# A change to a kernel

A Trainium2 kernel in Tile. Each change is traced through the code before it is run; then its result is given, and at the end why.

## The inputs

From the reference program:

~~~python
D_MODEL = 1024
BATCH = 1
SEQ = 512
DEPTH = 1
HEAD_DIM = 64
A_HEADS = 6
A_BRANCHES = ((128, 1), (512, 4), (2048, 16))
B_HEADS = 4
B_KEY_DIM = 32
B_VAL_DIM = 64
B_GATE_RANK = 16
B_GATE_TAU = 16.0
B_CHUNK = 16
C_HEADS = 6
C_BLOCK = 256
C_TOPK = 3
C_QCHUNK = 16
REL_BUCKETS = 32
REL_MAX_DIST = 2048
D_FF = 4 * D_MODEL
EPS = 1e-6
NEG_INF = -1e30
A_WIDTH = A_HEADS * HEAD_DIM
B_QK = B_HEADS * B_KEY_DIM
B_WIDTH = B_HEADS * B_VAL_DIM
C_WIDTH = C_HEADS * HEAD_DIM
MIX_WIDTH = A_WIDTH + B_WIDTH + C_WIDTH
IN_SIZES = (A_WIDTH, A_WIDTH, A_WIDTH, B_QK, B_QK, B_WIDTH, B_WIDTH, B_GATE_RANK, C_WIDTH, C_WIDTH, C_WIDTH)
IN_WIDTH = sum(IN_SIZES)
kernel_name = "hybrid_dilated_gla_moba_block"
_drawn_inputs = setup_inputs
def setup_inputs(seed: int = 0) -> dict:
    key = jax.random.key(seed)
    ks = jax.random.split(key, 14)
    f32 = jnp.float32
    nrm = lambda k, shape, s: (jax.random.normal(k, shape, f32) * s)
    return {
        "x": nrm(ks[0], (BATCH, SEQ, D_MODEL), 1.0),
        "norm1_w": 1.0 + nrm(ks[1], (DEPTH, D_MODEL), 0.02),
        "w_in": nrm(ks[2], (DEPTH, D_MODEL, IN_WIDTH), D_MODEL ** -0.5),
        "gla_w_a2": nrm(ks[3], (DEPTH, B_GATE_RANK, B_QK), B_GATE_RANK ** -0.5),
        "gla_b_a": nrm(ks[4], (DEPTH, B_QK), 0.1),
        "gla_norm_w": 1.0 + nrm(ks[5], (DEPTH, B_WIDTH), 0.02),
        "w_out": nrm(ks[6], (DEPTH, MIX_WIDTH, D_MODEL), MIX_WIDTH ** -0.5),
        "norm2_w": 1.0 + nrm(ks[7], (DEPTH, D_MODEL), 0.02),
        "w_ff1": nrm(ks[8], (DEPTH, D_MODEL, D_FF), D_MODEL ** -0.5),
        "w_ff2": nrm(ks[9], (DEPTH, D_FF, D_MODEL), D_FF ** -0.5),
        "rel_bias": nrm(ks[10], (REL_BUCKETS, A_HEADS + C_HEADS), 0.2),
        "final_norm_w": 1.0 + nrm(ks[11], (D_MODEL,), 0.02),
    }
def setup_inputs(seed=0):
    import zlib
    import numpy as np
    out = dict(_drawn_inputs(seed))
    spreads = {}
    factors = {'norm1_w': 3.58,
     'gla_b_a': 4.015,
     'gla_norm_w': 8.0,
     'norm2_w': 10.307,
     'final_norm_w': 8.026,
     'rel_bias': 3.944}
    for name, (base, spread) in spreads.items():
        noise = np.random.default_rng([zlib.crc32(name.encode()), seed]).standard_normal(out[name].shape)
        drawn = base * np.exp(spread * noise) if base else spread * noise
        out[name] = __import__('jax').numpy.asarray(drawn.astype(out[name].dtype))
    for name, factor in factors.items():
        out[name] = (out[name] * factor).astype(out[name].dtype)
    return out
~~~

## The kernel

This version passes the check below. Parts that the changes do not touch are left out, as marked.

~~~python
import math
from contextlib import ExitStack
import numpy as np
import concourse.bass as bass
import concourse.tile as tile
from concourse import mybir
from concourse._compat import with_exitstack
F32 = mybir.dt.float32
F32R = mybir.dt.float32r
I32 = mybir.dt.int32
AF = mybir.ActivationFunctionType
OP = mybir.AluOpType
AX = mybir.AxisListType
S = 512
D = 1024
KT = D // 128
NT = S // 128
NB = S // 128
EPS = 1e-6
BIG = 1e30
LEVELS = (64, 32, 16, 8, 4, 2, 1)
KBS = ((2,), (1, 3), (0,))
KO = (0, 1, 3, 4, 2, 5, 6, 7)
TAU = 1.0 / 16.0
LC, LT, LW, LN, WARM = 1.0, 0.5, 1.0, 0.0, 9
BIGS, SLOTS, WPAIRS, SCRATCH = 43, 22, 5, 2048
NC = 5
# ... lines 28 to 38 stand in the diff
    def __init__(self, eng, method, args, kw):
        self.eng, self.method, self.args, self.kw = eng, method, args, kw
        self.out = args[0]
        self.part = 128 if method == "dma_start" else args[0].shape[0]
        outs = [args[0]]
        inner = [a for a in list(args[1:]) + [v for k, v in kw.items() if k != "accum_out"] if isinstance(a, bass.AP)]
        if kw.get("accum_op") is not None:
            inner.append(args[0])
        if kw.get("accum_out") is not None:
            outs.append(kw["accum_out"])
        if method == "tensor_tensor_reduce":
            outs.append(inner.pop())
        self.outs = [part_name(o) for o in outs]
        self.ins = [part_name(a) for a in inner]
        n = 1
        for c in args[0].shape[1:]:
            n *= c
        if eng == "tensor":
            wide, long = inner[-1].dtype == F32, max(n, 250) / 2400
            if method != "matmul":
                self.cost = 0.109
            elif wide and inner[-1].shape[0] == 32:
                self.cost = 0.061
            elif wide:
                self.cost = n / 1200 if args[0].shape[0] == 64 else 0.002 + max(n / 600, 0.21)
            else:
                self.cost = 0.0135 + long
        elif eng == "scalar":
            few = sum(a.shape[-1] == 1 and n > 4 for a in inner) + ("accum_out" in kw)
            self.cost = 0.09 + n / 1200 + 0.093 * few
        elif eng == "vector":
# ... lines 70 to 73 left out
            rate = 2.1 if method == "tensor_tensor_scan" or method == "copy_predicated" and args[0].shape[-1] < 4 else rate
            self.cost = 0.075 + n * rate / 1000 + 0.06 * sum(a.shape[-1] == 1 and n > 4 for a in inner)
        elif eng == "gpsimd":
            self.cost = 0.15 + n * (0.9 if method == "memset" else 2.1) / 1000
        if method == "dma_start":
            self.cost = 0.06 if eng != "gpsimd" else 1.0 if "accum_op" in kw else 0.6
            self.size = 4 * n * args[0].shape[0] * (2 if "accum_op" in kw else 1)
# ... lines 81 to 89 left out
PE, ACT, DVE, POOL, SP = (Engine(n) for n in ("tensor", "scalar", "vector", "gpsimd", "sync"))
class Plan:
    LAT = 0.12
    def __init__(self, nc, resources):
        self.nc = nc
        self.part = dict(scalar=128, vector=128)
        self.clock = dict(tensor=0.0, scalar=0.0, vector=0.0, gpsimd=0.0, sync=0.0, dge=0.0, dma=0.0)
        self.ready = {}
        self.done = {}
        self.free = {k: [0.0] * n for k, n in resources.items()}
        self.streams = []
        self.now = 0.0
    def spawn(self, gen, prio=0):
        self.streams.append(dict(gen=gen, prio=prio, item=None, at=self.now, sent=None, n=len(self.streams)))
    def fire(self, key, t=None):
        self.done[key] = self.now if t is None else t
    def give(self, res):
        self.free[res].append(self.now)
    def start(self, op, at):
        shift = 0.12 * (op.eng in self.part and min(op.part, self.part[op.eng]) < 128)
        return max([self.clock[op.eng] + shift, at] + [self.ready.get(n, 0.0) for n in op.ins])
    def issue(self, op, at):
# ... lines 112 to 116 left out
        if op.method == "dma_start":
            self.clock["dge"] = max(self.clock["dge"], t) + 0.47
            self.clock["dma"] = max(self.clock["dma"], self.clock["dge"] + 0.65) + op.size / 360e3 * (1 + 0.3 * ("turn" in op.outs[0] + op.ins[0]))
            end = self.clock["dma"] + (ZL if op.outs[0][:2] == "zt" else 3.0 if op.outs[0][:2] == "wl" else 0.9 if op.eng != "gpsimd" or "accum_op" in op.kw else PL)
        for n in op.outs:
            self.ready[n] = max(self.ready.get(n, 0.0), end + self.LAT)
        return end
    def best(self, st):
        def end(o):
            return self.start(o, st["at"]) + o.cost + st["item"].late.get(o.eng, 0.0)
        return min(st["item"].ops, key=end) if isinstance(st["item"], Any) else st["item"]
    def run(self):
        while self.streams:
            cand, moved = None, False
            for st in list(self.streams):
                while True:
                    if st["item"] is None:
                        try:
                            moved = True
                            self.now = st["sent"] if st["sent"] is not None else st["at"]
# ... lines 137 to 141 left out
                    if isinstance(it, tuple):
# ... lines 143 to 145 left out
                        elif kind == "wait":
# ... lines 147 to 156 left out
                        continue
# ... lines 158 to 160 left out
                    if cand is None or (t, st["prio"], st["n"]) < cand[:3]:
                        cand = (t, st["prio"], st["n"], st, o)
                    break
            if cand is None:
                if moved:
                    continue
# ... lines 167 to 169 left out
            t, _, _, st, o = cand
# ... lines 171 to 175 left out
def hybrid_block_kernel(ctx: ExitStack, tc: tile.TileContext, x0_d, xT_d, x_d, w0_d, wv_d, wqk_d, w1_d, w2_d,
# ... lines 177 to 184 left out
    BANKS = dict(mm=2, s=2, pt=2, o=1, g=1)
    plan = Plan(nc, dict(BANKS, raw=3, w=WPAIRS, big=BIGS, raw1=9, raw2=8, part=5, lev=4, cnt=1, few=1))
    spawn, fire, give = plan.spawn, plan.fire, plan.give
    late = dict(copy=LC, tt=LT)
    def slot(name, dt=F32, shape=(128, 512)):
        return sp.tile(list(shape), dt, name=name, tag="slot", bufs=SLOTS)
    def big(name, dt=F32, shape=(128, 1024)):
        return wp.tile(list(shape), dt, name=name, tag="big", bufs=BIGS)
    def small(name, shape):
        return sp.tile(list(shape), F32, name=name, tag="small_" + "_".join(map(str, shape)), bufs=16 if shape[1] <= 2 else 8 if shape[1] == 4 else 3)
    def bank(tag, name):
        return ps.tile([128, 512], F32, name=name, tag=tag, bufs=BANKS[tag])
    def f32(ap):
        return ap.bitcast(F32)
    def copy(out, src):
        return Any(ACT.activation(out, src, AF.Copy), DVE.tensor_copy(out, src), late=dict(vector=late["copy"]))
    def tt(out, a, b, op, dve=None):
        return Any(DVE.tensor_tensor(out, a, b, op=op), POOL.tensor_tensor(out, a, b, op=op),
                   late=dict(vector=late["tt"] if dve is None else dve))
# ... lines 204 to 226 left out
    for _ in range(2):
# ... lines 228 to 234 left out
    for _ in range(8):
# ... lines 236 to 240 left out
    def piece(key, src, n=1024):
        pieces.append((key, src, n))
    def fetch():
        for key, src, n in pieces[1:]:
# ... lines 245 to 256 left out
            raw = raws[key] = big("wraw")
            yield SP.dma_start(raw[:, :n], src)
            fire(("raw", key))
    def parts(key, src, n=1024, dram=None):
# ... lines 261 to 263 left out
        hi = big("wh", F32R)
        lo = big("wl", F32R)
# ... lines 266 to 281 left out
        yield POOL.dma_start(lo, dram, accum_op=OP.add)
# ... lines 283 to 287 left out
    def cut():
        for key, src, n in pieces:
            if key[0] in ("x", "x3"):
                continue
            yield ("wait", ("raw", key))
# ... lines 293 to 342 left out
    def sums1(u):
# ... lines 344 to 352 left out
        if u < 2:
            yield ("wait", ("yr", 2, 1) if u == 0 else ("yr", 1, 1))
# ... lines 355 to 364 left out
        yield DVE.tensor_tensor(a21, a11, a21, op=OP.add)
        fire(("B1", u, 4))
        yield DVE.tensor_tensor(a11, s1, a11, op=OP.add)
        fire(("B1", u, 2))
        yield ("wait", ("cut1", u, 3))
        yield DVE.tensor_tensor(a12, a12, a11, op=OP.add)
# ... lines 371 to 375 left out
        for _ in range((0, 0, 1, 1, 1, 1, 1)[n] if u == 0 else (0, 0, 1, 0, 1, 2, 1)[n]):
            give("big")
        for _ in range((0, 0, 1, 1, 1, 1, 1)[n] if u == 0 else (0, 0, 0, 0, 1, 2, 1)[n]):
            give("raw1")
    quads = {}
    def fetch2():
        yield ("wait", ("cut1", 1, 3))
        for c in range(1, NC):
            last = c == NC - 1
            B[c] = {}
            for ns, q in (((0,), (0, 0)), ((4, 2) if last else (4, 2, 6), (1, 1)), ((1,), (1, 0)), ((6,), (1, 1)), ((3,), (0, 1)), ((5,), (1, 1))):
                if ns == (6,) and not last:
                    continue
                ts = []
# ... lines 390 to 402 left out
    def sums2(c, ns):
        def added(ts, q):
            for ip in range(2):
                yield POOL.dma_start(ts[ip], w2_d[c, q[0], q[1], ip], accum_op=OP.add)
        ts = B[c][ns[0]]
# ... lines 408 to 446 left out
        for ip in range(2):
# ... lines 448 to 451 left out
        for ip in range(2):
# ... lines 453 to 458 left out
        for ip in range(2):
# ... lines 460 to 463 left out
        for ip in range(2):
# ... lines 465 to 468 left out
    B = {}
# ... lines 470 to 497 left out
    def scaled_x(k):
        if k == 0:
# ... lines 500 to 505 left out
            yield ("wait", ("wh", ("0", 0)))
# ... lines 507 to 516 left out
        yield ACT.activation(xh[k], xT[k], AF.Copy, scale=nw[:, 0, k:k + 1])
# ... lines 518 to 525 left out
        yield DVE.tensor_tensor(ssx, ssx, sq, op=OP.add)
        fire(("ssx", k))
    def newton(y, m, t):
        yield DVE.tensor_tensor(t, y, y, op=OP.mult)
        yield DVE.scalar_tensor_tensor(t, t, -0.5, m, op0=OP.mult, op1=OP.mult)
        yield DVE.scalar_tensor_tensor(y, t, 1.5, y, op0=OP.add, op1=OP.mult)
    def rsqrt(y, m, t):
        yield ACT.activation(y, m, AF.Ln)
        yield ACT.activation(y, y, AF.Exp, scale=-0.5)
# ... lines 535 to 545 left out
        yield POOL.dma_start(gw, bass.AP(tensor=gw_d.tensor, offset=gw_d.offset, ap=[[0, 128], [1, 256]]))
# ... lines 547 to 568 left out
        yield DVE.tensor_tensor(dl, diag, f32(dh), op=OP.subtract)
# ... lines 570 to 573 left out
        yield [PE.matmul(rps, ones, d, start=(d is dh), stop=(d is dl)) for d in (dh, dl)]
# ... lines 575 to 605 left out
    hs = [{} for _ in range(NC)]
    def halves(c, f):
        j, ip, i = f // 4, f // 2 % 2, f % 2
        if (j, ip) not in hs[c]:
# ... lines 610 to 614 left out
    def mix_out(k, src, res, p=None):
# ... lines 616 to 633 left out
    def first():
        for k in range(KT):
            yield ("wait", ("xh", k) if k else "xh00")
            yield ("wait", ("wh", ("0", k)))
            wh, wl = loaded.pop(("0", k))
# ... lines 639 to 653 left out
    def gla():
# ... lines 655 to 672 left out
        yield PE.matmul(zps, wa2, alT, start=True, stop=True)
        ab = slot("ab")
        la = slot("la")
        yield ACT.activation(ab, zps, AF.Abs, bias=bav)
        yield DVE.tensor_scalar(la, zps, bav, 0.0, op0=OP.add, op1=OP.min)
# ... lines 678 to 680 left out
        yield DVE.tensor_tensor(kB, acc_k, R, op=OP.mult)
# ... lines 682 to 685 left out
        yield ACT.activation(ab, ab, AF.Exp, scale=-1.0)
        yield ACT.activation(ab, ab, AF.Ln, bias=1.0)
        yield DVE.tensor_tensor(la, la, ab, op=OP.subtract)
        b = slot("b")
        yield DVE.tensor_tensor_scan(b, smask, la, 0.0, op0=OP.mult, op1=OP.add)
        fire("b")
        attn = []
        for _ in range(2):
# ... lines 694 to 701 left out
        for l0 in range(0, len(LEVELS), 2):
# ... lines 703 to 718 left out
            if len(pair) == 1:
# ... lines 720 to 726 left out
                ops += [PE.matmul(up, kend[:, n * 128:(n + 1) * 128], vB[n // 2][:, n % 2, :], start=(n % 2 == 0), stop=True,
                                  skip_group_check=True) for n, up in enumerate(ups)]
# ... lines 729 to 770 left out
        for _ in range(3):
# ... lines 772 to 816 left out
        yield ACT.activation(ek, ek, AF.Exp, scale=TAU)
        yield DVE.tensor_tensor(ek, kB, ek, op=OP.mult)
# ... lines 819 to 821 left out
        yield ACT.activation(eq, b, AF.Exp, scale=TAU)
        yield DVE.tensor_tensor(eq, qB, eq, op=OP.mult)
        qk = slot("qk")
        yield DVE.tensor_tensor(qk, qB, kB, op=OP.mult)
# ... lines 826 to 840 left out
    def attention(e):
# ... lines 842 to 846 left out
        for p in range(6):
# ... lines 848 to 884 left out
            for kbs in KBS:
# ... lines 886 to 888 left out
                pt = bank("pt", "ptp")
# ... lines 890 to 899 left out
    def values():
        for ps_ in ((0, 1), (2, 3), (4, 5)):
# ... lines 902 to 914 left out
            for p, po in zip(ps_, pos):
# ... lines 916 to 923 left out
                for kbs in () if p in XP else KBS:
                    th = [st.pop(("th", p, e, kbs))[0] for e in range(2)]
                    n = 0
                    for kb in kbs:
                        w_ = slice(n, n + 512 - 128 * kb)
                        n = w_.stop
                        for e in range(2):
# ... lines 931 to 933 left out
                            ops.append(PE.matmul(po[rows, 128 * kb:], v, th[e][:, w_], start=(kb == 2), stop=(kb == 0),
                                                 skip_group_check=True))
# ... lines 936 to 945 left out
        yield ACT.activation(P, P, AF.Exp, bias=mn, scale=-1.0, accum_out=z[:, key[2]:key[2] + 1])
# ... lines 947 to 963 left out
    def moved(p, e, P):
# ... lines 965 to 973 left out
        both = ("turned", p) in plan.done
# ... lines 975 to 1001 left out
    def dense(acc, w, ah, al, first, last, ks=range(8), cols=slice(0, 512), k0=0):
        wh, wl = w
        ks = list(ks)
        for i, k in enumerate(ks):
            w_ = slice((k0 + i) * 128, (k0 + i + 1) * 128)
            yield [PE.matmul(acc, ww[:, w_], xx[:, cols], start=(first and i + j == 0),
                             stop=(last and i == len(ks) - 1 and j == 2))
                   for j, (ww, xx) in enumerate(((wh, ah[k]), (wh, al[k]), (wl, ah[k])))]
    def v_out(g, t, acc):
        n = 512 if g else 256
        v = vS[g, t] = vT[(g, t - t % 2) if g else (0, 0)][:, t % (2 if g else 4)]
        yield ACT.activation(v, acc[:, :n], AF.Copy, scale=rstd[:, t:t + 1])
        fire(("v", g, t))
        if not g:
            sg, rg = (x[:, t % 2] for x in gates[t // 2])
            yield ACT.activation(rg, acc[:, n:], AF.Copy, scale=nrstd[:, t:t + 1])
        give("mm")
# ... lines 1019 to 1021 left out
        yield [DVE.tensor_scalar(sg, rg, 80.0, None, op0=OP.min), DVE.tensor_tensor(rg, rg, gw, op=OP.mult)]
# ... lines 1023 to 1025 left out
    def v_proj(g):
        if not gates:
            gates.extend(tuple(slot(x, shape=(128, 2, 256)) for x in ("sg", "rg")) for _ in range(2))
        hl = []
        for c in range(4):
            yield ("wait", ("w", ("v", g, c)))
            hl.append(loaded.pop(("v", g, c)))
        for t in range(NT):
            yield ("take", "mm")
            acc = bank("mm", "vps")
            ts = slice(t * 128, (t + 1) * 128)
            for k in range(KT):
                wh, wl = hl[k // 2]
                w_ = slice((k % 2) * 512, (k % 2) * 512 + 512)
                yield [PE.matmul(acc, xx[:, ts], ww[:, w_], start=(k + j == 0), stop=(k == 7 and j == 2))
                       for j, (xx, ww) in enumerate(((xh[k], wh), (xl[k], wh), (xh[k], wl)))]
# ... lines 1042 to 1051 left out
            if t % (2 if g else 4) == 0:
                yield ("take", "big")
                vT[g, t] = big("v", shape=(128, 2, 512) if g else (128, 4, 256))
                if t:
                    fire("vT")
            spawn(v_out(g, t, acc), 0.5)
    def q_out(p, acc):
        yield ("wait", "R")
        tq = slot("tq")
        rv = bass.AP(tensor=acc.tensor, offset=acc.offset + 127, ap=[acc.ap[0], [128, NB], [-1, 128]])
        yield DVE.tensor_tensor(tq.rearrange("p (n l) -> p n l", l=128), rv,
                                Rn8.rearrange("p (n l) -> p n l", l=128), op=OP.mult)
        give("mm")
# ... lines 1065 to 1070 left out
        yield DVE.tensor_tensor(q2[0][64:128], tq[0:64], f32(q2[0][0:64]), op=OP.subtract)
        yield DVE.tensor_tensor(q2[1][0:64], tq[64:128], f32(q2[1][64:128]), op=OP.subtract)
        fire(("q", p))
    def k_out(p, acc):
        tk = slot("tk")
        yield DVE.tensor_tensor(tk, acc, R, op=OP.mult)
        give("mm")
# ... lines 1078 to 1087 left out
        yield DVE.tensor_tensor(kl[0][0:64], tk[0:64], f32(k2[0][0:64]), op=OP.subtract)
        yield DVE.tensor_tensor(kl[1][64:128], tk[64:128], f32(k2[1][64:128]), op=OP.subtract)
# ... lines 1090 to 1092 left out
    klz = [big("klz", F32R, (128, 2, 512)) for _ in range(3)]
    klz = [[k[:, e] for e in range(2)] for k in klz]
    for _ in range(3):
        plan.free["big"].pop()
    def qk_proj(p):
        for i, out in enumerate((q_out, k_out)):
            yield ("wait", ("w", ("qk", p, i)))
            yield ("take", "mm")
            acc = bank("mm", "qkps")
            yield from dense(acc, loaded.pop(("qk", p, i)), xh, xl, True, True)
            give_w()
            spawn(out(p, acc), 0.5)
    gates = []
    def gate(i):
# ... lines 1107 to 1109 left out
        y, d = (slot(x, shape=(128, 2, 256)) for x in ("y", "d"))
        yield ACT.activation(sg, sg, AF.Exp)
        yield ACT.activation(y, sg, AF.Ln, bias=1.0)
        yield ACT.activation(y, y, AF.Exp, scale=-1.0)
        yield [DVE.scalar_tensor_tensor(d, sg, 1.0, y, op0=OP.add, op1=OP.mult),
               DVE.scalar_tensor_tensor(d, d, -2.0, y, op0=OP.add, op1=OP.mult),
               DVE.tensor_tensor(rg, d, rg, op=OP.mult)]
        G.append(rg.rearrange("p t c -> p (t c)"))
# ... lines 1118 to 1120 left out
    yq = {}
    ssq = {}
    def square_sum(t, half):
        q = small("ssq", (128, 1))
        yield ACT.activation(slot("junk"), x3[t, half], AF.Square, accum_out=q)
        if t in ssq:
            yield DVE.scalar_tensor_tensor(ssq[t], q, 1.0 / D, ssq[t], op0=OP.mult, op1=OP.add)
            fire(("ssq", t))
        else:
            ssq[t] = small("m", (128, 1))
            yield DVE.tensor_scalar(ssq[t], q, 1.0 / D, EPS, op0=OP.mult, op1=OP.add)
    def inv_rms(t):
# ... lines 1133 to 1137 left out
        yield DVE.scalar_tensor_tensor(tmp, y, m, y, op0=OP.mult, op1=OP.mult)
        yield DVE.scalar_tensor_tensor(y, tmp, -3.0, y, op0=OP.add, op1=OP.mult)
        st["inv", t] = y
    def x2_out(t, half):
        both = t in ssq
        yield from square_sum(t, half)
        if both:
# ... lines 1145 to 1147 left out
            y0 = [slot("y0") for _ in range(2)]
            yield [DVE.scalar_tensor_tensor(y0[hf], x3[t, hf], y, st["nw2"][:, hf * 512:hf * 512 + 512], op0=OP.mult, op1=OP.mult)
                   for hf in range(2)]
            scaled.append(t)
            if len(scaled) == NT:
                give("big")
            for hf in range(2):
                spawn(y_out(t, hf, y0[hf]), 0)
    def load_nw():
        yield ("wait", ("values", 4))
        yield ("take", "big")
        st["nw2"] = t = big("nw2")
        yield SP.dma_start(t, bass.AP(tensor=nw2_d.tensor, offset=nw2_d.offset, ap=[[0, 128], [1, 1024]]))
        yield ACT.activation(t, t, AF.Copy, scale=-0.5)
        nc.scalar.preload_act_table_set("abs_reciprocal_sqrt_and_small")
        plan.clock["scalar"] += 1.3
        fire("nw2")
    scaled = []
    def y_out(t, half, y0):
        r = (("pt", "pt"), ("o", "g"))[t % 2][half]
        yield ("take", r)
        pt = bank(r, "yps")
# ... lines 1170 to 1206 stand in the diff
                yield ("wait", ("y", t, half))
            U[n] = yq[half, j][:2]
            fire(("U", n))
        yield ("wait", ("yq", 1, 0))
        for q in ((0, 0, 1), (3, 1, 1), (5, 1, 0)):
            spawn(whole(*q), 2)
        for t in range(2):
            yield ("wait", ("yr", t, 0))
        r11, r12, r21, r22 = (yq[q][-1] for q in ((0, 1), (0, 0), (1, 1), (1, 0)))
        yield ("take", "big")
        t1 = big("yt", shape=(128, 4, 256))
        yield DVE.tensor_tensor(t1, r12, r11, op=OP.subtract)
        give("big")
        yield from split(1, t1)
        for t in range(2):
            yield ("wait", ("yr", t, 1))
        yield DVE.tensor_tensor(t1, r22, t1, op=OP.subtract)
        yield from split(2, t1)
        yield DVE.tensor_tensor(r22, r12, r22, op=OP.subtract)
        give("big")
        yield from split(4, r22)
        give("big")
        yield DVE.tensor_tensor(r21, r21, t1, op=OP.subtract)
# ... lines 1230 to 1233 left out
    def square(h, key):
        yield Any(ACT.activation(h, h, AF.Square), DVE.tensor_tensor(h, h, h, op=OP.mult), late=dict(vector=1.0))
        fire(("hq", *key))
    def a_parts(c):
        def new(name, dt=F32):
            return slot(name, dt, (128, 2, 256))
        def split(n, src, sign=1):
            for ip in range(2):
                yield ("take", "part")
                hi, lo = new("Ah", F32R), new("Al", F32R)
                if sign > 0:
                    yield ACT.activation(hi, src[ip], AF.Copy)
                    yield DVE.tensor_tensor(lo, src[ip], f32(hi), op=OP.subtract)
                else:
                    yield ACT.activation(hi, src[ip], AF.Copy, scale=-1.0)
                    yield DVE.scalar_tensor_tensor(lo, src[ip], -1.0, f32(hi), op0=OP.mult, op1=OP.subtract)
                A[c, n, ip] = (hi, lo)
                fire(("A", c, n, ip))
        def quad(j, half):
            return [hs[c][j, ip][:, half] for ip in range(2)]
# ... lines 1254 to 1260 left out
        def ready(j, half):
            for ip in range(2):
                if c:
                    yield ("wait", ("hq", c, j, ip, half))
# ... lines 1265 to 1283 left out
        s3 = yield from made("s3", q00, q01, OP.subtract)
# ... lines 1285 to 1297 left out
        s1 = yield from made("s1", q01, q11, OP.subtract if c else OP.add)
        s2 = yield from made("s2", s1, q00, OP.subtract)
# ... lines 1300 to 1305 left out
        if not c:
            yield from split(1, q10)
            s4 = yield from made("s4", q10, s2, OP.subtract)
        else:
# ... lines 1310 to 1312 left out
            for ip in range(2):
                yield DVE.scalar_tensor_tensor(s4[ip], q10[ip], -1.0, s2[ip], op0=OP.mult, op1=OP.subtract)
# ... lines 1315 to 1321 left out
    def tag(c, b):
        return (dict(X="mm", Y="s", W="s") if not c else dict(X="s", Y="mm", W="pt") if c < NC - 1 else dict(X="s", Y="pt", W="mm"))[b]
    def add(c, i, q, accs, cols=(slice(0, 512),)):
        n, b_, _, targets = products(c)[i]
        for blk, half, sign in targets:
            t = 2 * blk + q
            if not c:
                yield ("wait", ("x3", t, half))
            if c == NC - 1 and n != 5:
                yield ("prio", 1.3 + i + 2 * (n == 4))
            if c and n == 0:
                yield ("take", tag(c, "Y"))
                bks[c]["Y", q] = [bank(tag(c, "Y"), "f2Y")]
                yield ACT.activation(bks[c]["Y", q][0], accs[0], AF.Copy)
                continue
            for acc, cs in zip(accs, cols):
                a, x = acc[:, :cs.stop - cs.start], x3[t, half][:, cs]
                yield DVE.tensor_tensor(x, a, x, op=OP.add) if sign > 0 else DVE.tensor_tensor(x, x, a, op=OP.subtract)
            if c in (0, NC - 1) and not any((blk, half) == g[:2] for p in products(c)[i + 1:] for g in p[3]):
                if not c:
                    spawn(x2_out(t, half), 0)
                else:
                    spawn(square_sum(t, half), 0)
                    spawn(weighted(t, half), 9)
        if not any(p[1] == b_ and not p[2] for p in products(c)[i + 1:]):
            give(tag(c, b_))
        fire(("add", c, b_, q))
    def tail(bk):
        ys = {}
        def total(t, acc, cs=slice(0, 512)):
            yield DVE.tensor_tensor(x3[t, 1][:, cs], x3[t, 1][:, cs], acc, op=OP.subtract)
        def squares(t, cs=slice(0, 512)):
            q = st["q", t] = small("ssq", (128, 1))
            yield ACT.activation(slot("junk")[:, cs], x3[t, 1][:, cs], AF.Square, accum_out=q)
        def mean(t):
            yield DVE.scalar_tensor_tensor(ssq[t], st.pop(("q", t)), 1.0 / D, ssq[t], op0=OP.mult, op1=OP.add)
# ... lines 1358 to 1360 left out
        def root(t):
            y, tmp = ys[t], small("tmp", (128, 1))
            yield DVE.scalar_tensor_tensor(tmp, y, ssq[t], y, op0=OP.mult, op1=OP.mult)
            yield DVE.scalar_tensor_tensor(y, tmp, -3.0, y, op0=OP.add, op1=OP.mult)
        def rows(t):
            return slice(t * 128, (t + 1) * 128)
        def second(t, cs=slice(0, 512), src=None):
            n, fs = cs.stop - cs.start, slice(512 + cs.start, 512 + cs.stop)
            of = slot("of")[:, :n]
            x_, f_ = (x3[t, 1][:, cs], fw[:, fs]) if src is None else (src, st["fwn"])
            yield DVE.scalar_tensor_tensor(of, x_, ys[t], f_, op0=OP.mult, op1=OP.mult)
            yield SP.dma_start(out_d[rows(t), fs], of)
        def first_half(t, eng, dma=SP):
            xw = st.pop(("xw", t))
            yield (ACT.activation(xw, xw, AF.Copy, scale=ys[t]) if eng is ACT else
                   eng.tensor_scalar(xw, xw, ys[t], None, op0=OP.mult))
            yield dma.dma_start(out_d[rows(t), :512], xw)
        c, one, two = NC - 1, slice(0, 256), slice(256, 512)
        yield ("wait", ("sum", c, 3, 0, 0))
        X = [bk["X", q][0] for q in range(2)]
        yield from total(2, X[0])
        fire(("add", c, "X", 0))
# ... lines 1383 to 1387 left out
        yield from total(3, X[1])
        yield from total(1, X[1][:, two], two)
        fire(("add", c, "X", 1))
        yield from squares(3)
        yield ("wait", "f2V")
        V = bk["X", 1][1][:, one]
        yield ACT.activation(V, x3[1, 1][:, two], AF.Copy, scale=-1.0)
# ... lines 1395 to 1401 left out
        yield from total(0, X[0])
# ... lines 1403 to 1408 left out
        yield from total(1, X[1][:, one], one)
# ... lines 1410 to 1417 left out
        yield ACT.activation(slot("junk")[:, one], V, AF.Square, scale=D ** -0.5, accum_out=q)
        yield DVE.tensor_tensor(ssq[1], q, ssq[1], op=OP.add)
        yield from estimate(1)
        yield from root(1)
        yield from second(1, two, V)
        yield ("wait", ("xw", 0))
        yield from first_half(0, ACT)
        yield ("wait", ("xw", 1))
        yield from first_half(1, ACT, ACT)
        yield from second(1, one)
    def weighted(t, half):
        yield ("wait", "fw")
        yield ("wait", ("w", ("2", NC - 1, 5, 1)))
        if "last w" not in st:
            st["last w"] = small("lw", (128, 1))
            yield POOL.tensor_copy(st["last w"], f32(loaded["2", NC - 1, 5, 1][1][:, :1]))
        st["xw", t] = xw = slot("xw")
        yield POOL.tensor_tensor(xw, x3[t, half], fw[:, half * 512:half * 512 + 512], op=OP.mult)
        fire(("xw", t))
    fw = None
    def load_fw():
        nonlocal fw
        yield ("wait", ("cut2", NC - 1, 1))
        yield ("take", "big")
        fw = big("fw")
        yield SP.dma_start(fw, bass.AP(tensor=fw_d.tensor, offset=fw_d.offset, ap=[[0, 128], [1, 1024]]))
        yield ACT.activation(fw, fw, AF.Copy, scale=-0.5)
        st["fwn"] = slot("fwn")[:, :256]
        yield ACT.activation(st["fwn"], fw[:, 768:], AF.Copy, scale=-1.0)
# ... lines 1447 to 1453 stand in the diff
                if (j, ip) not in hs[c]:
                    yield ("take", "big")
                    hs[c][j, ip] = big("h", F32, (128, 2, 2, 256))
                h = hs[c][j, ip][:, half].rearrange("p a b -> p (a b)")
                if part is None:
                    yield ACT.activation(h, acc, AF.Relu)
                else:
                    yield DVE.tensor_tensor(h, acc, part, op=OP.add if ip or not half else OP.subtract)
                if r:
                    give(r)
                else:
                    fire(("uy", u, n))
                if part is not None:
# ... lines 1467 to 1478 stand in the diff
                yield ACT.activation(t, bk["Z" if n == 1 and not u else "VWV"[n]], AF.Copy)
                fire(("uy", u, n))
                if not u and n == 1:
                    give(tag1(u, "Z"))
                if not u and n == 2:
                    yield ("wait", ("uy", u, 1))
                    yield DVE.tensor_tensor(t, t, kept[1], op=OP.add)
                    yield from total(0, 0, bk["W"], t, tag1(u, "W"))
            elif n == 3:
                yield ("wait", ("uy", u, 0))
                yield from total(0, 1, bk["X"], kept.get(0), tag1(u, "X"))
            elif n == 4:
                yield from total(1, 0, bk["V"], kept[1], None)
            elif n == 5:
                yield from total(0, 0, bk["W"], kept[2], tag1(u, "W"))
            else:
                yield from total(1, 1, bk["V"], None, tag1(u, "V"))
        def units(u):
            bks, kepts = ({u: {}, u + 1: {}} for _ in range(2))
            for u, n in paired(u):
                bk, kept = bks[u], kepts[u]
                b_, new, after = (("V", True, None), ("W", True, None), ("V", False, 0), ("X", True, None),
                                  ("V", False, 2), ("W", False, 1), ("V", False, 4))[n]
                if not u and b_ == "W":
                    b_, new, after = ("W" if n == 5 else "Z"), True, None
                yield ("wait", ("w", ("1", u, n)))
                yield ("wait", ("U", n))
                if n == 3 and u > 1:
# ... lines 1507 to 1525 stand in the diff
            yield from units(u)
            if u == 6:
                for _ in range(6):
                    give("part")
            yield from ff2(u // 2 + 1)
    bks = {}
    def ff2(c):
            bk = bks[c] = {}
            if c == NC - 1:
                spawn(tail(bk), -3)
            for o, (n, b_, new, _) in enumerate(products(c)):
                if c and n == 1:
                    new = False
                for q in range(2):
                    if new:
                        yield ("take", tag(c, b_))
                        bk[b_, q] = [bank(tag(c, b_), "f2" + b_)]
                end = c == NC - 1 and n in (2, 3, 5)
                if end and n == 5:
                    yield ("take", "o")
                    bk[b_, 1].append(bank("o", "f2V"))
                    fire("f2V")
                halves = (slice(0, 256), slice(256, 512))
                one = (slice(0, 512),)
                cut_ = {q: halves if len(bk[b_, q]) == 2 else one for q in range(2)}
                steps = [(ip, i, q, (j,)) for q in range(2) for j in range(len(cut_[q])) for ip in range(2) for i in range(2)] if end or not c or n in (2, 3, 5) else [
                    (ip, i, q, range(len(cut_[q]))) for ip in range(2) for i in range(2) for q in range(2)]
                seen = {}
                for ip, i, q, js in steps:
# ... lines 1555 to 1557 left out
                    wh, wl = loaded["2", c, n, ip]
                    ts = slice(q * 128, q * 128 + 128)
                    m = seen[q, js[0]] = seen.get((q, js[0]), -1) + 1
                    if not new and m + js[0] == 0:
                        k_ = ("add", c, "X" if n == 1 else b_, q)
# ... lines 1563 to 1567 left out
                    for h_ in js:
                        cs = cut_[q][h_]
                        ws = slice(i * 512 + cs.start, i * 512 + cs.stop)
                        yield [PE.matmul(bk[b_, q][h_][:, :cs.stop - cs.start], aa[:, i, ts], ww[:, ws], start=(new and m + j == 0),
                                         stop=(m == 3 and j == 2), skip_group_check=True)
                               for j, (aa, ww) in enumerate(((ah, wh), (al, wh), (ah, wl)))]
# ... lines 1574 to 1582 left out
                    elif m == 3:
                        spawn(add(c, o, q, [bk[b_, q][h_] for h_ in js], [cut_[q][h_] for h_ in js]), -1 if end else 1 if c else 0)
# ... lines 1585 to 1605 left out
    for half in range(2):
        for t in range(NT):
            piece(("x3", t, half), x_d[t * 128:(t + 1) * 128, half * 512:half * 512 + 512])
    def first_x():
        for i, cs in enumerate((slice(0, 272), slice(272, 528))):
# ... lines 1611 to 1623 left out
    def start():
        key, src, n = pieces[0]
        yield ("take", "raw")
        yield ("take", "big")
        raw = raws[key] = big("wraw")
        yield ACT.dma_start(raw[:, :n], src)
        fire(("raw", key))
# ... lines 1631 to 1634 left out
        for t, _ in zr:
            yield POOL.memset(t, 0.0)
        yield ("take", "mm")
        warm = bank("mm", "warm")
        for _ in range(WARM):
            yield PE.matmul(warm[:, :128], f32(ones), f32(ones), start=True, stop=True)
        give("mm")
# ... lines 1642 to 1696 left out
def kernel(x, norm1_w, w_in, gla_w_a2, gla_b_a, gla_norm_w, w_out, norm2_w, w_ff1, w_ff2, rel_bias, final_norm_w):
# ... lines 1698 to 1704 left out
    aq, ak, av, bq, bk, bv, br, ba, cq, ck, cv = np.split(
# ... lines 1706 to 1727 left out
    for name, arr in ins.items():
        arr = np.ascontiguousarray(arr)
        arrays[f"in_{name}"] = arr
        args.append(nc.dram_tensor(f"in_{name}", arr.shape, mybir.dt.from_np(arr.dtype), kind="ExternalInput").ap())
    args.append(nc.dram_tensor("out_0", (512, 1024), F32, kind="ExternalOutput").ap())
# ... lines 1733 to 1736 left out
~~~

## The check

Each version is built for the chip and then run in the instruction-level simulator with its race detector on. The run must end, and the outputs must be finite and agree with the reference within bounds. A version can fail by a data race, a semaphore race, a deadlock, NaN or inf, wrong values, a read of memory that it has not written, or a refusal by the build. The simulator fills memory that was never written with NaN and refuses most reads of bytes that still belong to an earlier tile. Tile gives a tile its slot at its first write; tiles of one tag take their slots in the order in which the code first writes them, while other ready work may be reordered; a deadlock over slots is found when the kernel is built.

## Change 1, to the kernel above

~~~diff
--- before.py
+++ after.py
@@ -28,11 +28,14 @@
 ZL, PL = 4.5, 3.2
 XP = (0, 1, 2, 3, 4)
 NH = 4
+MERGED = (3, 6)
 def part_name(ap):
     name = ap.tensor.name
     if name[:2] in ("xh", "xl"):
         return f"{name}:{ap.offset // 512 % 2}"
-    if name[:2] in ("yh", "yl", "yr"):
+    if name[:2] in ("yh", "Uh"):
+        return f"{name}:{ap.offset // 128 % 4}"
+    if name[:2] in ("yr", "ya", "yl"):
         return f"{name}:{ap.offset // 128 % 2}"
     return name
 class Op:
@@ -1170,37 +1173,46 @@
         yield [PE.transpose(pt[:, i * 128:(i + 1) * 128], y0[:, i * 128:(i + 1) * 128], ident) for i in range(4)]
         src = pt.rearrange("p (k c) -> p k c", k=4)
         yield ("wait", ("yq", half, t // 2))
-        *split_, raw = (x[:, :, t % 2 * 128:t % 2 * 128 + 128] for x in yq[half, t // 2])
+        *split_, raw = yq[half, t // 2]
+        ts = slice(t % 2 * 128, t % 2 * 128 + 128)
         if split_:
-            hi, lo = split_
-            if half == t // 2:
-                yield ACT.activation(hi, src, AF.Copy)
-                yield DVE.tensor_tensor(lo, src, f32(hi), op=OP.subtract)
-            else:
-                yield ACT.activation(hi, src, AF.Copy, scale=-1.0)
-                yield DVE.scalar_tensor_tensor(lo, src, -1.0, f32(hi), op0=OP.mult, op1=OP.subtract)
+            wide = len(split_[0].shape) == 4 and split_[0].shape[1] == 2
+            for src_, hi, lo in ([(src[:, 2 * s_:2 * s_ + 2], y[:, :, 0, ts], y[:, :, 1, ts]) for s_, y in enumerate(split_)] if wide else
+                                 [(src, split_[0][:, :, ts], split_[1][:, :, ts])]):
+                if half == t // 2:
+                    yield ACT.activation(hi, src_, AF.Copy)
+                    yield DVE.tensor_tensor(lo, src_, f32(hi), op=OP.subtract)
+                else:
+                    yield ACT.activation(hi, src_, AF.Copy, scale=-1.0)
+                    yield DVE.scalar_tensor_tensor(lo, src_, -1.0, f32(hi), op0=OP.mult, op1=OP.subtract)
             fire(("y", t, half))
-        yield ACT.activation(raw, src, AF.Copy)
+        yield ACT.activation(raw[:, :, ts], src, AF.Copy)
         give(r)
         fire(("yr", t, half))
     def y_tiles():
         yield ("wait", ("values", 4))
         for j in (1, 0):
             for kh in range(2):
-                kinds = (("yh", F32R), ("yl", F32R), ("yr", F32))[2 * (kh == j == 0):]
+                kinds = (("yh", "yh") if {(0, 1): 0, (1, 1): 3, (1, 0): 5}.get((kh, j)) in MERGED else ("ya", "yl")) * (kh + j > 0) + ("yr",)
                 for _ in kinds:
                     yield ("take", "big")
-                yq[kh, j] = [big(n, d, (128, 4, 256)) for n, d in kinds]
+                yq[kh, j] = [big(n, F32R, (128, 2, 2, 256)) if n == "yh" else big(n, F32 if n == "yr" else F32R, (128, 4, 256)) for n in kinds]
                 fire(("yq", kh, j))
     U = {}
     def y_sums():
         def split(n, src):
             yield ("take", "big")
             yield ("take", "big")
-            hi, lo = big("Uh", F32R, (128, 4, 256)), big("Ul", F32R, (128, 4, 256))
-            yield ACT.activation(hi, src, AF.Copy)
-            yield DVE.tensor_tensor(lo, src, f32(hi), op=OP.subtract)
-            U[n] = (hi, lo)
+            if n not in MERGED:
+                U[n] = hi, lo = big("Ua", F32R, (128, 4, 256)), big("Ul", F32R, (128, 4, 256))
+                yield ACT.activation(hi, src, AF.Copy)
+                yield DVE.tensor_tensor(lo, src, f32(hi), op=OP.subtract)
+                fire(("U", n))
+                return
+            U[n] = [big("Uh", F32R, (128, 2, 2, 256)) for _ in range(2)]
+            for s_, t in enumerate(U[n]):
+                yield ACT.activation(t[:, :, 0], src[:, 2 * s_:2 * s_ + 2], AF.Copy)
+                yield DVE.tensor_tensor(t[:, :, 1], src[:, 2 * s_:2 * s_ + 2], f32(t[:, :, 0]), op=OP.subtract)
             fire(("U", n))
         def whole(n, half, j):
             for t in (2 * j, 2 * j + 1):
@@ -1447,7 +1459,74 @@
         fire("fw")
     def ffn():
         def tag1(u, b_):
-            return dict(V="mm", W="o", X="g")[b_] if u > 1 else dict(V=("s", "mm"), W="og", X=("s", "mm"), Z="s")[b_][u]
+            wide = dict(V=6, W=5, X=3).get(b_) in MERGED
+            return dict(V=(("mm", "mm"), ("o", "g"))[u % 2] if wide else ("mm",), W=("pt", "pt")[:1 + wide], X=("s", "s")[:1 + wide])[b_] if u > 1 else dict(V=("s", "mm"), W="og", X=("s", "mm"), Z="s")[b_][u]
+        def wide_out(u, n, bk, kept):
+            c, j = u // 2 + 1, u % 2
+            def block(ip, half):
+                if (j, ip) not in hs[c]:
+                    yield ("take", "big")
+                    hs[c][j, ip] = big("h", F32, (128, 2, 2, 256))
+                return hs[c][j, ip][:, half]
+            def regions(h, accs, m):
+                if len(accs) == 1:
+                    return [(h.rearrange("p a b -> p (a b)"), accs[0])] * (not m)
+                return [(h[:, i], a[:, m * 256:m * 256 + 256]) for i, a in enumerate(accs)]
+            def moved_in(h, accs):
+                for o, a in regions(h, accs, 0):
+                    yield ACT.activation(o, a, AF.Copy)
+                yield from added(h, accs, (1,))
+            def added(h, accs, parts_=(0, 1), src=None):
+                ms = [m for m in parts_ if not m or any(x in seen for x in MERGED)]
+                for m in ms:
+                    for (o, a), (s_, _) in zip(regions(h, accs, m), regions(h if m or src is None else src, accs, m)):
+                        yield DVE.tensor_tensor(o, a, s_, op=OP.add)
+            def freed(b_):
+                for r in tag1(u, b_):
+                    give(r)
+            def finish(h, ip, half):
+                f = h.rearrange("p a b -> p (a b)")
+                yield ACT.activation(f, f, AF.Relu, scale=1.0 if ip or half else -1.0)
+                yield from square(f, (c, j, ip, half))
+            if n == 0:
+                rs = tag1(u, "X")
+                bk["X"] = []
+                for i, r in enumerate(rs):
+                    yield ("take", r)
+                    bk["X"].append(bank(r, "f1X"))
+                xs, vs = bk["X"], bk["V"]
+                both = 0 in MERGED
+                if len(xs) == len(vs):
+                    pairs_ = [(x, v) if both or len(xs) == 1 else (x[:, :256], v[:, :256]) for x, v in zip(xs, vs)]
+                elif len(xs) == 1:
+                    pairs_ = [(xs[0][:, i * 256:i * 256 + 256], vs[i][:, :256]) for i in range(2)]
+                else:
+                    pairs_ = [(xs[i][:, :256], vs[0][:, i * 256:i * 256 + 256]) for i in range(2)]
+                for x, v in pairs_:
+                    yield ACT.activation(x, v, AF.Copy, scale=-1.0)
+                fire(("uy", u, n))
+                return
+            ip, half = {1: (1, 0), 2: (0, 0), 3: (0, 1), 4: (1, 0), 5: (0, 0), 6: (1, 1)}[n]
+            b_ = "?WVXVWV"[n]
+            seen = [x for x in dict(V=(0, 2, 4, 6), W=(1, 5), X=(0, 3))[b_] if x <= n]
+            h = slot("up", shape=(128, 2, 256)) if n < 3 else (yield from block(ip, half))
+            if n < 3:
+                kept[n] = h
+            if n in (4, 5):
+                yield ("wait", ("uy", u, n - 3))
+                yield from added(h, bk[b_], src=kept[n - 3])
+            elif n in (3, 6) and not any(x in seen for x in MERGED) and len(bk[b_]) == 1:
+                yield ACT.activation(h.rearrange("p a b -> p (a b)"), bk[b_][0], AF.Relu)
+                freed(b_)
+                yield from square(h.rearrange("p a b -> p (a b)"), (c, j, ip, half))
+                return
+            else:
+                yield from moved_in(h, bk[b_])
+            fire(("uy", u, n))
+            if n in (3, 5, 6):
+                freed(b_)
+            if n > 2:
+                yield from finish(h, ip, half)
         def unit_out(u, n, bk, kept):
             c, j = u // 2 + 1, u % 2
             def total(ip, half, acc, part, r):
@@ -1467,12 +1546,6 @@
                     yield ACT.activation(h, h, AF.Relu, scale=1.0 if ip or half else -1.0)
                 yield from square(h, (c, j, ip, half))
             if n == 5 and not u:
-                return
-            if n == 0 and u > 1:
-                yield ("take", tag1(u, "X"))
-                bk["X"] = bank(tag1(u, "X"), "f1X")
-                yield ACT.activation(bk["X"], bk["V"], AF.Copy, scale=-1.0)
-                fire(("uy", u, n))
                 return
             if n < 3:
                 t = kept[n] = slot("up")
@@ -1507,19 +1580,30 @@
                     new, after = False, 0
                 if new:
                     r = tag1(u, b_)
-                    yield ("take", r)
-                    bk[b_] = bank(r, "f1" + b_)
+                    for x in (r,) if u < 2 else r:
+                        yield ("take", x)
+                    bk[b_] = bank(r, "f1" + b_) if u < 2 else [bank(x, "f1" + b_) for x in r]
                 if after is not None:
                     yield ("wait", ("uy", u, after))
                 wh, wl = loaded["1", u, n]
-                uh, ul = U[n]
                 for i in range(2):
                     for k in range(4):
                         w_ = slice(k * 256 + i * 128, k * 256 + i * 128 + 128)
-                        yield [PE.matmul(bk[b_][:, i * 256:i * 256 + 256], ww[:, w_], xx[:, k], start=(new and i + k + m == 0),
+                        uh, ul = (U[n][k // 2][:, k % 2, m] if n in MERGED else U[n][m][:, k] for m in range(2))
+                        if u > 1 and n in MERGED:
+                            both = U[n][k // 2][:, k % 2].rearrange("p a b -> p (a b)")
+                            yield [PE.matmul(bk[b_][i], wh[:, w_], both, start=(new and k == 0), stop=(k == 3), skip_group_check=True),
+                                   PE.matmul(bk[b_][i][:, :256], wl[:, w_], uh, start=False, stop=(k == 3), skip_group_check=True)]
+                            continue
+                        single = u < 2 or len(bk[b_]) == 1
+                        acc = (bk[b_] if u < 2 else bk[b_][0])[:, i * 256:i * 256 + 256] if single else bk[b_][i][:, :256]
+                        yield [PE.matmul(acc, ww[:, w_], xx, start=(new and i * single + k + m == 0),
                                          stop=(k == 3 and m == 2), skip_group_check=True)
                                for m, (ww, xx) in enumerate(((wh, uh), (wh, ul), (wl, uh)))]
                 give_w()
+                if u > 1:
+                    spawn(wide_out(u, n, bk, kept), 1)
+                    continue
                 spawn(unit_out(u, n, bk, kept), 1)
         for u in range(0, 8, 2):
             spawn(a_parts(u // 2 + 1), 2)
~~~

### Trace

1. Hunks in order.
- Constants and `part_name`: `MERGED = (3, 6)`; names "yh" and "Uh" split in four, "ya" and "yl" in two. Host-side timing keys only.
- `y_out`, `y_tiles`, `split`: merged units get two tiles of shape (128, 2, 2, 256), high and low side by side; the others keep a high and a low tile of (128, 4, 256). Tag "big".
- `tag1`: for u > 1 returns tuples of PSUM tags. `wide_out`: new evacuation for u > 1. `unit_out` loses its `n == 0 and u > 1` block.
- `units`: bank lists, a 512-column matmul for merged n, per-bank `start`.

2. Do the U tiles exist under their new layout? `y_tiles` maps (1, 1) to 3, which is in MERGED, so yq[1,1] is yh, yh, yr. `whole(3, 1, 1)` takes `yq[half, j][:2]`, the two yh tiles. In `y_out`, `wide` is true for them; `src[:, 2 * s_:2 * s_ + 2]` is (128, 2, 128) and `y[:, :, 0, ts]` is (128, 2, 128). Both halves t = 2, 3 fill columns 0:128 and 128:256. For (0, 0) `split_` is empty and the `if split_` guards the index. For n = 6 the call to `split` lies in left-out lines; `split` itself writes `t[:, :, 0]`, then `t[:, :, 1]`, for both tiles before `fire`. Each kind still takes one "big" per tile, so the count is unchanged.

3. Does the reader use the same indices? `U[n][k // 2][:, k % 2, m]` gives the high part at m = 0 and the low at m = 1; k = 0, 1 come from tile 0, and k = 2, 3 from tile 1. `both` is 512 contiguous F32R columns, one bank of output, within the 512 limit. For u < 2 the old three matmuls are kept, with `single` true and `start` at i + k + m == 0. This closes.

4. Banks for u > 1. `wide` is true for V (6) and X (3), false for W (5). V is mm, mm for even u and o, g for odd u; W is one pt; X is s, s. Could the two X takes of u = 2 and u = 3 hold one bank each? Streams are scanned in spawn order in `run`, and each frees X at n = 3 through `freed`. The order of `paired` is left out, so nothing further is claimed.

5. V by hand, u = 2. n = 0 is not merged and V has two banks, so `single` is false: acc is `bk["V"][i][:, :256]`, and `start` is true at k = 0, m = 0 for each i. The Trainium skill's PSUM page says that a first matmul clears the written-bits of the whole 2 KiB bank; so columns 256:512 are clear. n = 2 and n = 4 add on columns 0:256. n = 6 issues `wh` against `both` with `start` false: columns 0:256 add, 256:512 overwrite at k = 0 and add at k = 1 to 3. `wl` against `uh` adds on 0:256. The sum of the halves is right for V.

6. W: one bank, `start` at i + k + m == 0 in n = 1, then n = 5 adds. `added` for n = 5 waits on ("uy", u, 2) and adds kept[2]; signs in `finish` give -1 only for (0, 0), the same as the old Relu scale. n = 4 waits on ("uy", u, 1) and adds kept[1]. Each `tensor_tensor` has one PSUM input and one SBUF input. These match.

7. X by hand, u = 2. In `wide_out` at n = 0, `both = 0 in MERGED` is false. xs and vs both have length 2, so `pairs_` is `(x[:, :256], v[:, :256])`. ACT writes -V into columns 0:256 only. Who writes columns 256:512 of the two f1X tiles? No other line in `wide_out` does.

8. Then n = 3: the lines `if n == 3 and u > 1:` and `new, after = False, 0` make `start=(new and k == 0)` false for every k. The 512-column matmul therefore runs on X with no clearing. Is a bit clear in columns 256:512, as it was for V? ACT writes do not alter bits, as the same PSUM page states, so the state is that left by the bank's last matmul user.

9. That user: after `units(0)` comes `ff2(1)`, where `tag(1, "X")` is "s". It takes an "s" bank for q = 0 and q = 1, and `cut_` is `one`, that is `slice(0, 512)`, so its matmuls write all 512 columns. Every bit of both s banks is set. The seed in columns 0:256 needs precisely that, since matmuls must add onto -V.

10. So for k = 0 the product wh * ul is added in columns 256:512 to the old f2X sums of `ff2(1)`. No line zeroes them. For u = 3 the same banks hold the sums of u = 2's X, with bits set again, and again only 0:256 is seeded. Later chunks repeat this.

11. Does the result reach an output? For n = 3, b_ is "X" and `seen` is [0, 3], 3 being merged. `moved_in` copies `a[:, :256]`, then `added(h, accs, (1,))` adds `a[:, 256:512]` into h. The residue is a full-size feed-forward partial sum, whereas the intended term is the small low-part correction. `finish` applies Relu and square, and h then feeds `a_parts` and the output.

12. Could it show as NaN? The stale columns hold finite sums from f2X, so NaN has no source here. Could it show as a refused read? The DVE read of 256:512 comes after matmuls of the new tile wrote those bytes; only the accumulation itself touches the earlier tile's data, and whether that counts as a read is not shown. Ordering holds: "uy" waits and Tile's dependencies cover the ACT seed and the DVE reads.

13. Weighing: U layout, V and W close. X columns 256:512 are certain to be added onto earlier sums on every schedule, from u = 2 on. The forecast is finite wrong values, with a refused read of another tile's data as the second possibility if accumulation is counted as a read.

Verdict before the run: it gives wrong values (chance of passing: 14 in 100).

### Result

The version read memory that it had not written, or went out of bounds.

~~~text
RuntimeError: Attempt to read data for psum tensor f1X_3727 (id: 148) accessed memory that's potentially conflicting with
  - f2X_3369 (line 199, id: 139)
~~~

## Trying a fix

Steps 7 to 10 found this fault: f1X_3727 is the new tile whose columns 256:512 nobody seeds, and f2X_3369 is the old one accumulated onto. A repair can put zero there, correct whether the written-bits are set or clear; start=True would lose -V.

~~~diff
--- before.py
+++ after.py
@@ -1505,4 +1505,7 @@
                 for x, v in pairs_:
                     yield ACT.activation(x, v, AF.Copy, scale=-1.0)
+                if len(xs) == 2 and not both:
+                    for x, (_, v) in zip(xs, pairs_):
+                        yield ACT.activation(x[:, 256:], v, AF.Copy, scale=0.0)
                 fire(("uy", u, n))
                 return
~~~

Each f1X bank now holds -V in columns 0:256 and zero in 256:512 before `fire(("uy", u, n))` lets n = 3 accumulate. The zero is a finite V sum times 0.0, so no NaN enters, and no bank or slot is added. The remaining risks are the n = 6 matmul into V columns 256:512, which relies on cleared bits and came later than this error, and a planned order moved by two more ScalarE operations per unit. Neither outweighs the clear match. Chance of passing: 80 in 100.

The patched version passed the check.

The run confirms that zeros in columns 256:512 of both X banks remove the refusal and that the outputs agree with the reference within bounds; the patched version was not run on a chip. The patch cures the fault and gives up no part of the change, at the price of two small ScalarE writes before ("uy", u, 0) for each u > 1. V needed no such mend. The forecast's "came later than this error" for n = 6 rests on the left-out order of `paired`, so it is a likely guess.

## Why change 1 failed

The rule that decides the case is in the Trainium skill's PSUM page: a matmul without `start` adds where the written-bit is set, ScalarE writes leave the bits alone, and 0 is the only seed safe whether a bit is set or clear. Before the change X had one bank, and `yield ACT.activation(bk["X"], bk["V"], AF.Copy, scale=-1.0)` seeded all its 512 columns.

By the same page a chip would add the stale sums silently and give wrong values (not run).

The trace in hindsight. Steps 7 to 10 reach the real cause; the miss is in the class. Step 12 says "only the accumulation itself touches the earlier tile's data, and whether that counts as a read is not shown", and step 13 then put finite wrong values first.

The check's own text settled most of it: the simulator "refuses most reads of bytes that still belong to an earlier tile". An addition into PSUM takes the old content as an operand, and steps 9 and 10 had already argued that the bits were set and the bytes were f2X's. A refusal stops the run, so no output is compared.

Step 4 raised a question about u = 2 and u = 3 holding one "s" bank each and left it open. The failing version reached the simulator, so the build found no such deadlock, and the patched version passed too.

Step 5 holds: V's first matmul has `start` true and clears the whole bank's bits, which is why V needs no zeros.

To carry over. When a matmul is widened in a group seeded by ScalarE or VectorE with `start` false, check that every new column either is covered by the seed, with its written-bit set unless the seed there is 0, or is not seeded and has its written-bit clear. Where neither holds and the bytes still belong to an earlier tile, this simulator refuses the accumulation as a read of that tile before any values are compared.
